# A change to a kernel

A Trainium2 kernel in raw Bass. Each change is traced through the code before it is run; then its result is given, and at the end why.

## The inputs

From the reference program:

~~~python
D_MODEL = 1024
BATCH = 1
SEQ = 256
DEPTH = 2
DEC_BATCH = 8
DEC_SEQ = 4
PAST_LEN = 2048
PAGE_SIZE = 128
RET_HEADS = 4
RET_DK = 64
RET_DV = 128
ML_HEADS = 4
ML_DH = 128
CONV_W = 4
RW_HEADS = 8
RW_DH = 64
RW_LORA_W = 64
RW_LORA_A = 64
RW_LORA_G = 128
RET_W = RET_HEADS * RET_DV
ML_W = ML_HEADS * ML_DH
RW_W = RW_HEADS * RW_DH
BRANCH_W = RET_W
N_BRANCH = 3
RW_COLS = 3 * RW_W + RW_LORA_W + RW_LORA_A + RW_LORA_G
IN_SPLITS = (RET_HEADS * RET_DK, RET_HEADS * RET_DK, RET_W, RET_W,
             ML_W, ML_W, ML_HEADS, ML_HEADS, ML_W,
             RW_COLS, N_BRANCH * D_MODEL)
RW_SPLITS = (RW_W, RW_W, RW_W, RW_LORA_W, RW_LORA_A, RW_LORA_G)
N_IN = sum(IN_SPLITS)
D_FF = 2816
N_EXPERTS = 8
TOP_K = 2
D_FF_EXPERT = 1408
N_DENSE = (DEPTH + 1) // 2
N_MOE = DEPTH // 2
CHUNK = 128
NORM_EPS = 1e-6
GN_EPS = 1e-5
RW_GN_EPS = 64e-5
ROPE_BASE = 10000.0
RW_DECAY_SCALE = 0.606531
kernel_name = 'hybrid_retention_mlstm_rwkv7_moe_step'
~~~

The reference program's inputs, by name, type and shape:

~~~text
x_prompt: float32 [1, 256, 1024]
x_sample: float32 [8, 4, 1024]
state_ret: float32 [2, 8, 4, 64, 128]
state_mlstm_C: float32 [2, 8, 4, 128, 128]
state_mlstm_n: float32 [2, 8, 4, 128]
state_mlstm_m: float32 [2, 8, 4]
state_mlstm_conv: float32 [2, 8, 3, 512]
state_rwkv: float32 [2, 8, 8, 64, 64]
state_rwkv_shift: float32 [2, 8, 1792]
norm_mix: float32 [2, 1024]
w_in: float32 [2, 1024, 7944]
ret_gn: float32 [2, 512]
ml_conv_w: float32 [2, 4, 512]
ml_conv_b: float32 [2, 512]
ml_wq: float32 [2, 4, 128, 128]
ml_wk: float32 [2, 4, 128, 128]
ml_bi: float32 [2, 4]
ml_bf: float32 [2, 4]
ml_gn: float32 [2, 512]
ml_skip: float32 [2, 512]
rw_mu: float32 [2, 1792]
rw_w0: float32 [2, 512]
rw_w2: float32 [2, 64, 512]
rw_a0: float32 [2, 512]
rw_a2: float32 [2, 64, 512]
rw_g2: float32 [2, 128, 512]
rw_kk: float32 [2, 512]
rw_ka: float32 [2, 512]
rw_rk: float32 [2, 512]
rw_gn_w: float32 [2, 512]
rw_gn_b: float32 [2, 512]
w_branch: float32 [2, 3, 512, 1024]
w_out: float32 [2, 1024, 1024]
norm_ffn: float32 [2, 1024]
ffn_w_gate: float32 [1, 1024, 2816]
ffn_w_up: float32 [1, 1024, 2816]
ffn_w_down: float32 [1, 2816, 1024]
moe_router: float32 [1, 1024, 8]
moe_w_gate: float32 [1, 8, 1024, 1408]
moe_w_up: float32 [1, 8, 1024, 1408]
moe_w_down: float32 [1, 8, 1408, 1024]
final_norm: float32 [1024]
~~~

## The kernel

This version passes the check below. Parts that the changes do not touch are left out, as marked.

~~~python
from contextlib import ExitStack
import concourse.bass as bass
import numpy as np
from concourse import mybir
F32 = mybir.dt.float32
ACT = mybir.ActivationFunctionType
ALU = mybir.AluOpType
AX_X = mybir.AxisListType.X
P = 128
DEPTH = 2
D = 1024
KT = D // P
TP, SB, ST = 256, 8, 4
TS = SB * ST
T = TP + TS
PAST = 2048
NH = 4
DK = 64
# ... lines 19 to 21 left out
XPAD = CONV - 1
XW = XPAD + TP + SB * (XPAD + ST)
FT = 11
NE = 8
# ... lines 26 to 28 left out
MAXEXTRA = (2 * T - 1) // MB
DOWN = [[f] for f in range(7)] + [[7, 8], [9, 10]]
DSL = len(DOWN)
CH = 64
NC = TP // CH + 1
NP4 = 4
NU = NC * NP4
# ... lines 36 to 41 left out
LEVELS = (2, 4, 8, 16, 32)
LEVEL_GROUPS = [3 if m < ST else 2 for m in LEVELS]
NJOIN = sum(LEVEL_GROUPS)
# ... lines 45 to 60 left out
CON = {}
# ... lines 62 to 67 left out
    CON[_n] = _at
    _at += _w
NCON = _at
# ... lines 71 to 79 left out
    half = DK // 2
# ... lines 81 to 83 left out
    same = (r[:, None] // DK == r[None, :] // DK)
# ... lines 85 to 106 left out
    put("ident64", np.tile(np.eye(CH), (2, 1)))
    def join(m):
        return np.where((t[:, None] // m + 1 == t[None, :] // m) & (t[:, None] // (2 * m) == t[None, :] // (2 * m)), -1.0, 0.0)
    put("join0", np.tile(join(1), (2, 1)))
    put("join0t", np.tile(join(1).T, (2, 1)))
# ... lines 112 to 132 left out
PLAN_N = 2 * (NE + MAXEXTRA + 1) + 1
# ... lines 134 to 150 left out
    first = np.zeros(PLAN_N)
# ... lines 152 to 168 left out
    def __init__(self, sem, per_layer=1):
        self.sem, self.per = sem, per_layer
    def __call__(self, layer, k=1):
        return self.sem, layer * self.per + k
class Part:
    def __init__(self, whole, offset):
        self.sem, self.whole, self.offset = whole.sem, whole, offset
    def __call__(self, layer, k=1):
        return self.whole(layer, self.offset + k)
# ... lines 178 to 191 left out
        per = [0] * RING
# ... lines 193 to 196 left out
    def after(self, passes, turns, padded=0):
# ... lines 198 to 210 left out
    first = 0
# ... lines 212 to 227 left out
def build(nc, a, o):
    with ExitStack() as ctx:
        def sb(name, shape):
            return ctx.enter_context(nc.sbuf_tensor(name, shape, F32))
        def sig(name, per_layer=1):
            return Signal(ctx.enter_context(nc.semaphore(name)), per_layer)
        ps = ctx.enter_context(nc.psum_tensor("ps", [P, 8, 512], F32))
# ... lines 235 to 239 left out
        con = sb("con", [P, NCON])
# ... lines 241 to 255 left out
        def at(start, *dims):
            n = int(np.prod(dims))
            assert start + n <= ARENA, (start, dims)
            v = arena[:, start:start + n]
            if len(dims) == 2:
                v = v.rearrange("p (a b) -> p a b", a=dims[0])
            if len(dims) == 3:
                v = v.rearrange("p (a b c) -> p a b c", a=dims[0], b=dims[1])
            if len(dims) == 4:
                v = v.rearrange("p (a b c d) -> p a b c d", a=dims[0], b=dims[1], c=dims[2])
            return v
        def C(name, w, rows=P, off=0):
            return con[0:rows, CON[name] + off:CON[name] + off + w]
# ... lines 269 to 317 left out
        BK = at(17982, NP4, NC, 2 * CH)
        KR = at(20542, NP4, NC, 2 * CH)
        UV = at(23102, NC, 512)
# ... lines 321 to 337 stand in the diff
        hid = at(7000, FT, T)
# ... lines 339 to 358 left out
        slot_ld = [sig(f"slot_loaded{s}") for s in range(RING)]
        slot_fr = [sig(f"slab_used{s}") for s in range(RING)]
        ld_head, ld_con, ld_x, ld_lw, ld_hist = sig("ld_head"), sig("ld_con"), sig("ld_x"), sig("ld_lw"), sig("ld_hist")
        ld_c0, ld_n0, ld_ret, ld_rw = sig("ld_c0"), sig("ld_n0"), sig("ld_ret"), sig("ld_rw")
        st_ml, st_small, st_ret, st_rw, st_y = sig("st_ml"), sig("st_small"), sig("st_ret"), sig("st_rw"), sig("st_y")
        dch, ach = sig("vector_chain"), sig("scalar_chain")
        nm_sq, nm_ms, nm_root, nm_xn = sig("nm_sq", 8), sig("nm_ms"), sig("nm_root"), sig("nm_xn", 8)
        proj, evac = sig("proj", NPROJ), sig("evac", NG)
        pads = sig("pads")
        conv_acc, xc_ok = sig("conv_acc"), sig("xc_ok")
        gate_v, gate_s = sig("gate_rows_vector", 2), sig("gate_rows_scalar", 3)
        u_abs, lf_ok = Part(gate_v, 0), Part(gate_v, 1)
        u_exp, gr_ok, er_ok = Part(gate_s, 0), Part(gate_s, 1), Part(gate_s, 2)
# ... lines 372 to 382 left out
        r_sp, r_spe, r_kb, r_ss, r_ssa = sig("r_sp"), sig("r_spe"), sig("r_kb", 8), sig("r_ss", 8), sig("r_ssa", 8)
# ... lines 384 to 403 stand in the diff
        g_done, s_done, h_done = sig("g_done"), sig("s_done"), sig("h_done")
        y_done = sig("y_done")
        rt_p, rt_v = sig("route_tensor", 3), sig("route_vector", 5)
        rt_lg, rt_pos, rt_ct = Part(rt_p, 0), Part(rt_p, 1), Part(rt_p, 2)
        rt_e, rt_sel, rt_cb, rt_cr, plan_ok = (Part(rt_v, k) for k in range(5))
# ... lines 409 to 417 left out
        TOK = ((0, P), (P, P), (TP, TS))
        block = ctx.enter_context(nc.Block())
        @block.sync
        def _(sp):
# ... lines 422 to 428 left out
            sp.dma_start(con[:, 0:CON_HEAD], a["con"][:, 0:CON_HEAD]).then_inc(ld_head.sem, 16)
# ... lines 430 to 441 left out
                        sp.dma_start(con[:, CON_HEAD:], a["con"][:, CON_HEAD:]).then_inc(ld_con.sem, 16)
# ... lines 443 to 477 left out
        def _(pe):
# ... lines 479 to 633 left out
            def retention_values(l, h):
# ... lines 635 to 645 left out
                mm(ps[:, bank, P:TP], rvt[:, 1, P * h:P * h + P], w[:, TP:TP + P], start=False, stop=False,
                   skip_group_check=True)
                mm(ps[:, bank, TP:T], rvt[0:TS, 2, P * h:P * h + P], w[0:TS, TP + P:PW], start=False, stop=False,
                   skip_group_check=True)
# ... lines 650 to 673 left out
            def rwkv_prepare(l):
# ... lines 675 to 698 left out
                for c in range(NC):
                    w = CH if c < NC - 1 else TS
                    for j in range(4):
                        last = pe.transpose(ps[0:w, 2 + c % 2, P * j:P * j + P], zs[:, 8 + j, CH * c:CH * c + w],
                                            C("ident", P))
                    last.then_inc(w_vt.sem, 1)
                    if 1 <= c < NC - 1:
# ... lines 706 to 851 stand in the diff
# ... lines 852 to 863 left out
            def fill(l, products):
                for _ in range(products):
                    u, k = filled[0] // PRODUCTS, filled[0] % PRODUCTS
                    if k == 0:
                        filled[1] = slab(turns)
                        if u == 0:
                            pe.wait_ge(*evac(l, NG))
                        else:
                            pe.wait_ge(*u_sig(l, u))
                    if k == KT:
                        if u % KT == 0:
                            pe.wait_ge(*hn_y(l, 1 + u // KT))
                        if u > 0:
                            pe.wait_ge(*u_add(l, u))
                    if k < KT:
                        unit_gate(l, filled[1], 0, k, k + 1)
                    else:
                        unit_branch(filled[1], 1, (y_ml, y_ret)[u // KT], k - KT, k - KT + 1)
                    filled[0] = (filled[0] + 1) % (PRODUCTS * NEARLY_DONE)
# ... lines 883 to 1027 left out
            for l in range(DEPTH):
# ... lines 1029 to 1055 left out
                fill(l, 60)
                rwkv_prepare(l)
# ... lines 1058 to 1065 stand in the diff
                head_norm(3 * l + 2, rw_o, rw_sq, C("cent64", P), C("ones64", P))
# ... lines 1067 to 1075 left out
        def _(act):
# ... lines 1077 to 1079 left out
            def link(ins):
                links[0] += 1
                ins.then_inc(ach.sem, 1)
# ... lines 1083 to 1089 stand in the diff
                    if n % 2 == 1:
                        act.wait_ge(*x_mix(n // 2, k + 1))
                    elif n == 2:
                        act.wait_ge(y_done.sem, CREDIT_Y + KT * (NDENSE - 1) + k + 1)
                    elif n > 2:
# ... lines 1095 to 1099 left out
            def projections(l, first, end):
                for n in range(first, end):
# ... lines 1102 to 1111 left out
                    if kind == "mx":
                        A(mxp[:, j, XPAD:XPAD + TP], src[:, 0:TP], ACT.Copy)
                        dst = mxp[:, j, XPAD + TP:].rearrange("p (b t) -> p b t", b=SB)[:, :, XPAD:]
                        last = A(dst, seq4(src[:, TP:T]), ACT.Copy)
                    elif kind == "zrw":
                        A(z[:, j, 1:1 + TP], src[:, 0:TP], ACT.Copy)
                        dst = z[:, j, 1 + TP:].rearrange("p (b t) -> p b t", b=SB)[:, :, 1:]
# ... lines 1119 to 1123 left out
                    elif kind in ("mv", "rv"):
                        m = TOK[part][1]
                        dst = (mvt if kind == "mv" else rvt)[0:m, part, 256 * piece:256 * piece + 256]
# ... lines 1127 to 1179 left out
            def retention(l):
                for h in range(NH):
                    act.wait_ge(*r_o(l, h + 1))
                    A(ret_o[:, h, :], ps[:, 6 + h % 2, 0:T], ACT.Copy).then_inc(r_oe.sem, 1)
                    projections(l, AT_RET + h, AT_RET + h + 1)
                act.wait_ge(*r_sp(l))
                A(Sp_ret, ps[:, 4, 0:256], ACT.Copy).then_inc(r_spe.sem, 1)
            def rwkv_prepare(l):
# ... lines 1188 to 1191 left out
                act.wait_ge(st_ret.sem, 32 * (l + 1))
# ... lines 1193 to 1212 left out
                unit_gates(l, "bonus", 1)
# ... lines 1214 to 1259 stand in the diff
                    if u >= 2:
# ... lines 1261 to 1276 left out
            def gathered(n):
                act.wait_ge(ga_p.sem, n * 2 + 1)
                A(xg[:, 0:4, :], ps[:, 4, :].rearrange("p (k n) -> p k n", k=4), ACT.Copy).then_inc(ga_a.sem, 1)
            def experts():
                act.wait_ge(*rt_e(0))
                A(ex, ex, ACT.Exp).then_inc(rt_ex.sem, 1)
                for n in (0, 2, 4):
                    act.wait_ge(xt_p.sem, n + 1)
                    m = TOK[n // 2][1]
                    A(xt[0:m, n // 2, 0:512], ps[0:m, n, :], ACT.Copy).then_inc(xt_a.sem, 1)
                gathered(0)
                for e in range(NE):
                    act.wait_ge(rt_bc.sem, 2 * e + 1)
                    A(comb[:, e, :], ps[:, e % 2, 0:T], ACT.Copy).then_inc(rt_cbe.sem, 1)
# ... lines 1291 to 1334 left out
        def _(dve):
            turns = Turns()
            links = [0]
            TT, TSC, STT = dve.tensor_tensor, dve.tensor_scalar, dve.scalar_tensor_tensor
            MUL, ADD, SUB, MAX, MIN = ALU.mult, ALU.add, ALU.subtract, ALU.max, ALU.min
            def link(ins):
                links[0] += 1
                ins.then_inc(dch.sem, 1)
                dve.wait_ge(dch.sem, links[0])
            def mid(ap, n):
                return ap.unsqueeze(1).broadcast_to([ap.shape[0], n, ap.shape[1]])
            def end(ap, n):
                return ap.unsqueeze(len(ap.shape)).broadcast_to(list(ap.shape) + [n])
# ... lines 1348 to 1526 left out
            def rwkv_prepare(l):
# ... lines 1528 to 1568 left out
                dve.wait_ge(st_ret.sem, 32 * (l + 1))
# ... lines 1570 to 1572 left out
                unit_sums(l, "bonus", 0, 1)
                link(TSC(rw_lw, rw_lw, -RW_DECAY, None, MUL))
                for j in range(4):
                    last = dve.tensor_tensor_scan(rw_e1[:, j, :], C("reset64", T), rw_lw[:, j, :], 0.0, MUL, ADD)
# ... lines 1577 to 1583 stand in the diff
                def blocks(dst, q, x, y):
                    for j in range(NP4):
                        out = dst[:, j, 0:NC - 1, CH * q:CH * q + CH]
# ... lines 1587 to 1595 left out
                dve.sem_inc(w_pre.sem, 1)
                unit_sums(l, "pre")
            def rwkv_gram(l):
                for c in range(NC):
                    mask = C("gram_p" if c < NC - 1 else "gram_s", P)
                    for p in range(2):
                        n = 2 * c + p
                        dve.wait_ge(*w_g1(l, n + 1))
                        TT(G[:, c, p, :].rearrange("p (j e) -> p j e", j=4),
# ... lines 1605 to 1634 stand in the diff
            def rwkv_invert(l):
                for m in range(len(LEVELS)):
                    for g in range(LEVEL_GROUPS[m]):
                        n = min(8, NU - 8 * g)
                        us = slice(8 * g, 8 * g + n)
                        dve.wait_ge(*w_p(l, join(m, g)))
                        src = ps[:, 5 + g, 0:CH * n].rearrange("p (a b) -> p a b", a=n)
# ... lines 1642 to 1680 stand in the diff
                        dve.wait_ge(*w_st(l, b - 1))
                    TSC(KBm[b % 2], BKt[:, NC - 1, :], C("bmask2", 1, P, b), None, MUL).then_inc(w_kb.sem, 1)
                    if b > 0:
                        rwkv_update(l, b - 1)
                rwkv_update(l, SB - 1)
# ... lines 1686 to 1694 stand in the diff
                link(last)
                for j in range(4):
                    last = STT(rw_o[:, j, :], rw_o[:, j, :], V(l, "gn_b", j), rw_bv[:, j, :], ADD, ADD)
                last.then_inc(hn_y.sem, 1)
                dve.wait_ge(*hn_y(l, 3))
                TT(y_rw[:, :, :], rw_o, rw_g, MUL).then_inc(rw_y.sem, 1)
            def unit_sums(l, place, first=0, end=None):
                for u in units_at(place, PRODUCTS)[first:end]:
                    s, used = turns.take()
                    dve.wait_ge(*u_sig(l, u + 1))
                    dve.wait_ge(slot_fr[s].sem, used + 1)
                    g, m = gate[:, u % 2, :], mixed[:, u % KT, :]
                    TT(m if u < KT else g, ps[:, 1, 0:T], g, MUL).then_inc(u_mul.sem, 1)
                    dve.wait_ge(*u_mul(l, u + 1))
                    if u < KT:
                        dve.sem_inc(u_add.sem, 1)
                    else:
                        TT(m, m, g, ADD).then_inc(u_add.sem, 1)
# ... lines 1713 to 1777 left out
                dve.tensor_copy(draft[0:1, :], PCON("first", PLAN_N, 1))
# ... lines 1779 to 1888 left out
        def _(pool):
            for l in range(DEPTH):
# ... lines 1891 to 1895 left out
                pool.dma_start(C0, a["C"][l]).then_inc(ld_c0.sem, 16)
                pool.dma_start(n0, a["n"][l]).then_inc(ld_n0.sem, 16)
                pool.wait_ge(*co_ok(l))
                pool.dma_start(o["conv"][l], conv_out[:, :, :]).then_inc(st_small.sem, 16)
                pool.wait_ge(*ml_out(l))
                pool.wait_ge(*ml_cpe(l))
                pool.dma_start(o["m"][l], m_out[:, :]).then_inc(st_ml.sem, 16)
                pool.dma_start(o["n"][l], n_out[:, :]).then_inc(st_ml.sem, 16)
                pool.dma_start(o["C_p"][l], Cp).then_inc(st_ml.sem, 16)
                pool.dma_start(o["C_s"][l], C0).then_inc(st_ml.sem, 16)
# ... lines 1906 to 1909 left out
                pool.dma_start(o["ret_p"][l], Sp_ret).then_inc(st_ret.sem, 16)
                pool.wait_ge(*r_ssa(l, 8))
                pool.dma_start(o["ret_s"][l], S0_ret).then_inc(st_ret.sem, 16)
# ... lines 1913 to 1935 stand in the diff
# ... lines 1936 to 1938 left out
    tiles = lambda v: v.reshape(v.shape[0], -1, P).transpose(0, 2, 1)
    x = _np.concatenate([f["x_prompt"].reshape(TP, D), f["x_sample"].reshape(TS, D)], 0)
    arrays = {"x": x.reshape(T, KT, P).transpose(2, 1, 0)}
    con, dec = shape_constants()
# ... lines 1943 to 1958 left out
    first = {"rq": 0, "rk": 256, "rv": 512, "rg": 1024, "mx": 1536, "mv": 2048, "mo": 2568, "zrw": 3080}
# ... lines 1960 to 1962 left out
    for n, (kind, j) in enumerate(EARLY + UNITS + OUTS):
        if kind == "unit":
            c0 = 4872 + j[0] * D + j[1] * P
# ... lines 1966 to 1970 left out
        else:
            c0 = first[kind] + 256 * j
            mix[:, n] = w_in[..., c0:c0 + 256].reshape(DEPTH, P, SLOT)
    arrays["mix"] = mix
    half = lambda w, ax: _np.stack(_np.split(w[0], 2, ax))
# ... lines 1976 to 1982 left out
    for k, tiles in enumerate(DOWN):
# ... lines 1984 to 1994 left out
    rw = _np.zeros((DEPTH, 2, DK, SB, NP4, 2, DK), _np.float32)
# ... lines 1996 to 2020 left out
    def heads(v, n):
        v = v.reshape(DEPTH, 2, DK, n, NP4, 2, DK)
        v = _np.stack([v[:, p, :, :, :, p, :] for p in range(2)], 1)
        return v.transpose(0, 3, 4, 1, 5, 2).reshape(DEPTH, n, 2 * NP4, DK, DK)
    rw_p, rw_s = heads(r["rw_p"], 1), heads(r["rw_s"], SB)
# ... lines 2026 to 2028 left out
~~~

## The check

Each version is built for the chip and then run in the instruction-level simulator with its race detector on. The run must end, and the outputs must be finite and agree with the reference within bounds. A version can fail by a data race, a semaphore race, a deadlock, NaN or inf, wrong values, a read of memory that it has not written, or a refusal by the build. The simulator fills memory that was never written with NaN and refuses most reads of bytes that still belong to an earlier tile.

## Change 1, to the kernel above

~~~diff
--- before.py
+++ after.py
@@ -321,17 +321,16 @@
         PL = at(25662, NP4, 4 + SB)
         rw_o = at(25710, 4, T)
         G = at(0, NC, 2, NP4 * P)
-        XT = at(5120, NU, 2 * CH)
-        Abd = at(7680, NU, P)
-        Xbd = at(10240, NU, P)
-        Xc = at(12800, NU, CH)
-        Yc = at(14080, NU, CH)
-        BKt = at(7680, NC, 512)
-        S0bd = at(10240, SB, NP4, P)
-        Sbd = at(14336, NP4, P)
-        Rn = at(14848, 512)
-        CX = at(15360, NP4, 2, TS)
-        KBm = [at(14848, 512), at(5120, 512)]
+        BKt = at(5120, NC, 512)
+        A = at(7680, NU, CH)
+        Xt = at(8960, NU, CH)
+        Xc = at(10240, NU, CH)
+        Yc = at(11520, NU, CH)
+        S0_rw = at(12800, SB, NP4, CH)
+        S_rw = at(14848, NP4, CH)
+        Rn = at(15104, NP4, CH)
+        KBm = [at(7680, 512), at(8192, 512)]
+        KRm = at(11520, NP4, SB * (TS + ST))
         rw_sq = at(0, 4, T)
         gates = at(1200, 4, T)
         y_rw = at(5700, 4, T)
@@ -384,20 +383,18 @@
         w_zs, w_thl, w_lora, w_lorae = sig("w_zs"), sig("w_thl"), sig("w_lora", 12), sig("w_lorae", 12)
         w_sq, w_ss, w_rk, w_bo = sig("w_sq"), sig("w_ss", 4), sig("w_rk"), sig("w_bo", 4)
         w_ssq, w_F, w_E, w_vt, w_vte = sig("w_ssq", 4), sig("w_F"), sig("w_E"), sig("w_vt", 5), sig("w_vte", 5)
-        w_pre, w_sz, w_zero, rw_y, w_ob = sig("w_pre"), sig("w_sz"), sig("w_zero", 6), sig("rw_y"), sig("w_ob", 5)
-        w_zuv, w_zab = Part(w_zero, 0), Part(w_zero, 4)
-        w_g1, w_g1e, w_g2, w_g2e = sig("w_g1", 10), sig("w_g1e", 10), sig("w_g2", 6), sig("w_g2e", 6)
+        w_pre, w_zuv, rw_y, w_ob = sig("w_pre"), sig("w_zero", 3), sig("rw_y"), sig("w_ob", 5)
+        w_g1, w_g1e, w_g2, w_g2e = sig("w_g1", 10), sig("w_g1e", 10), sig("w_g2", 3), sig("w_g2e", 3)
         w_x0 = sig("w_x0")
         w_y, w_ye, w_p, w_pe, w_t, w_te = (sig("w_y", NJOIN), sig("w_ye", NJOIN), sig("w_p", NJOIN), sig("w_pe", NJOIN),
-                                           sig("w_t", 16), sig("w_te", 8))
+                                           sig("w_t", 8), sig("w_te", 4))
         def join(m, g):
             return sum(LEVEL_GROUPS[:m]) + g + 1
-        w_to = sig("w_to", 8)
-        w_xt, w_bt, w_bte = sig("w_xt", 2), sig("w_bt", 5), sig("w_bte", 5)
-        w_r, w_rn, w_u, w_ue, w_s, w_su, w_oc = (sig("w_r", 5), sig("w_rn", 5), sig("w_u", 5), sig("w_ue", 5),
-                                                 sig("w_s", 4), sig("w_su", 4), sig("w_oc", 5))
-        w_oe = sig("w_oe", 5)
-        w_cx, w_cxe, w_ct = sig("w_cx"), sig("w_cxe"), sig("w_ct")
+        w_to = sig("w_to", 4)
+        w_bt, w_bte = sig("w_bt", 5), sig("w_bte", 5)
+        w_r, w_rn, w_u, w_ue, w_s, w_su = (sig("w_r", 5), sig("w_rn", 5), sig("w_u", 5), sig("w_ue", 5),
+                                           sig("w_s", 4), sig("w_su", 4))
+        w_oe, w_km = sig("w_oe", 5), sig("w_km")
         w_kb, w_st, w_sta = sig("w_kb", 8), sig("w_st", 8), sig("w_sta", 8)
         u_gate, u_sig, u_mul, u_add = sig("unit_gate", 24), sig("unit_sigmoid", 24), sig("unit_product", 24), sig("unit_sum", 24)
         f_out, x_mix = sig("f_out", 4), sig("x_mix", 8)
@@ -706,146 +703,148 @@
                         pe.wait_ge(*w_vte(l, c))
                 fill(l, 12)
                 pe.wait_ge(*w_vte(l, 5))
+            def half(q):
+                return slice(CH * q, CH * q + CH)
             def rwkv_gram(l):
                 pe.wait_ge(*w_pre(l))
                 for c in range(NC):
-                    for p in range(2):
-                        n, r = 2 * c + p, slice(CH * p, CH * p + CH)
-                        if n >= 4:
-                            pe.wait_ge(*w_g1e(l, n - 3))
+                    n = 2 * c
+                    if n >= 4:
+                        pe.wait_ge(*w_g1e(l, n - 2))
+                    for j in range(NP4):
+                        for q in range(2):
+                            last = mm(ps[:, 2 + (n + q) % 4, P * j:P * j + P], BK[half(q), j, c, :], KR[half(q), j, c, :],
+                                      start=True, stop=True)
+                            if j == NP4 - 1:
+                                last.then_inc(w_g1.sem, 1)
+                    if n >= 4:
+                        fill(l, 2)
+                for n in range(3):
+                    if n == 2:
+                        pe.wait_ge(*w_g2e(l, 1))
+                    for c in range(2 * n, min(2 * n + 2, NC)):
                         for j in range(NP4):
-                            last = mm(ps[:, 2 + n % 4, P * j:P * j + P], BK[r, j, c, :], KR[r, j, c, :],
-                                      start=True, stop=True)
-                        last.then_inc(w_g1.sem, 1)
-                        if n >= 4:
-                            fill(l, 1)
-                for n in range(6):
-                    p, c0 = n % 2, 2 * (n // 2)
-                    r = slice(CH * p, CH * p + CH)
-                    if n >= 2:
-                        pe.wait_ge(*w_g2e(l, n - 1))
-                    for c in range(c0, min(c0 + 2, NC)):
-                        for j in range(NP4):
-                            at_ = 256 * (c - c0) + CH * j
-                            last = mm(ps[r, 6 + n % 2, at_:at_ + CH], KR[r, j, c, 0:CH], BK[r, j, c, 0:CH],
-                                      start=True, stop=True)
+                            for q in range(2):
+                                at_ = 256 * (c - 2 * n) + CH * j
+                                last = mm(ps[half(q), 6 + n % 2, at_:at_ + CH], KR[half(q), j, c, 0:CH],
+                                          BK[half(q), j, c, 0:CH], start=True, stop=True)
                     last.then_inc(w_g2.sem, 1)
                 fill(l, 24)
             def rwkv_invert(l):
                 pe.wait_ge(*w_x0(l))
-                pe.wait_ge(*w_g2e(l, 6))
+                pe.wait_ge(*w_g2e(l, 3))
                 pe.wait_ge(*w_g1e(l, 10))
+                def pairs(out, left, right, g):
+                    for u in range(8 * g, min(8 * g + 8, NU)):
+                        for q in range(2):
+                            last = mm(ps[half(q), out, CH * (u - 8 * g):CH * (u - 8 * g) + CH], left[half(q), u, :],
+                                      right(q, u), start=True, stop=True)
+                    return last
+                for g in range(LEVEL_GROUPS[0]):
+                    pairs(2 + g, A, lambda q, u: Xc[half(q), u, :], g).then_inc(w_y.sem, 1)
                 for m in range(len(LEVELS)):
                     for g in range(LEVEL_GROUPS[m]):
-                        us = range(8 * g, min(8 * g + 8, NU))
-                        if m > 0:
-                            pe.wait_ge(*(w_te(l, 2 * m - 1), w_to(l, 2 * m - 1))[g])
-                        for u in us:
-                            last = mm(ps[:, 2 + g, CH * (u - 8 * g):CH * (u - 8 * g) + CH], Abd[:, u, :], Xc[:, u, :],
-                                      start=True, stop=True)
-                        last.then_inc(w_y.sem, 1)
-                    for g in range(LEVEL_GROUPS[m]):
-                        us = range(8 * g, min(8 * g + 8, NU))
                         pe.wait_ge(*w_ye(l, join(m, g)))
                         if m > 0:
-                            pe.wait_ge(*w_to(l, 2 * m))
-                            pe.wait_ge(*w_te(l, 2 * m))
-                        for u in us:
-                            last = mm(ps[:, 5 + g, CH * (u - 8 * g):CH * (u - 8 * g) + CH], Xbd[:, u, :],
-                                      Yc[:, u, :], start=True, stop=True)
-                        last.then_inc(w_p.sem, 1)
-                    if m < len(LEVELS) - 1:
-                        for q in range(4):
-                            pe.wait_ge(*w_pe(l, join(m, q // 2)))
-                            for k in range(4):
-                                u = 4 * q + k
-                                last = pe.transpose(ps[0:CH, 2 + q, P * k:P * k + P], Xc[:, u, :],
-                                                    C("ident", P))
-                            last.then_inc(w_t.sem, 1)
+                            pe.wait_ge(*(w_te, w_to)[g](l, m))
+                        pairs(5 + g, Xt, lambda q, u: Yc[half(q), u, :], g).then_inc(w_p.sem, 1)
+                    if m == len(LEVELS) - 1:
+                        continue
+                    for g in range(2):
+                        pe.wait_ge(*w_pe(l, join(m, g)))
+                        if m == 0 and g == 1:
+                            pe.wait_ge(*w_pe(l, join(0, 2)))
+                        pairs((4, 7)[g], Xc, lambda q, u: C("ident64", CH, P)[half(q), :], g).then_inc(w_t.sem, 1)
+                        pairs(2 + g, A, lambda q, u: Xc[half(q), u, :], g).then_inc(w_y.sem, 1)
             def rwkv_tokens(l):
                 fill(l, 2)
                 pe.wait_ge(*w_pe(l, NJOIN))
+                pe.wait_ge(*w_te(l, 4))
                 for c in range(NC):
                     for j in range(NP4):
                         last = pe.transpose(ps[:, 2 + c, P * j:P * j + P], BK[:, j, c, :], C("ident", P))
                     last.then_inc(w_bt.sem, 1)
             def head_cols(h):
                 return slice(CH * h, CH * h + CH)
-            def sample_old_state(l, j0):
-                if j0 == 0:
-                    pe.wait_ge(ld_rw.sem, 16 * (l + 1))
-                for j in (j0, j0 + 1):
+            def heads():
+                return [(j, q) for j in range(NP4) for q in range(2)]
+            def rwkv_rest(l, c):
+                for j, q in heads():
+                    last = mm(ps[half(q), 2, CH * j:CH * j + CH], G[CH:P, c, q, P * j:P * j + CH],
+                              UV[CH:P, c, head_cols(2 * j + q)], start=(j == 0), stop=False, skip_group_check=True)
+                if c == NC - 1:
+                    pe.wait_ge(*w_km(l))
+                    pe.wait_ge(ld_rw.sem, 32 * (l + 1))
                     for b in range(SB):
-                        dst = ps[:, 7, :].rearrange("p (j q n) -> p j q n", j=8, q=2)[:, j, :, ST * b:ST * b + ST]
-                        src = KR[:, j, NC - 1, :].rearrange("p (q n) -> p q n", q=2)[:, :, ST * b:ST * b + ST]
-                        last = mm(dst, S0bd[:, b, j, :], src, start=True, stop=True)
-                    if j == 3:
-                        last.then_inc(w_cx.sem, 1)
-                    fill(l, 1)
-            def rwkv_chunk(l, c):
-                sample = c == NC - 1
-                if c == 0:
-                    pe.wait_ge(*w_xt(l, 2))
-                    pe.wait_ge(*w_bte(l, 5))
-                    pe.wait_ge(*w_sz(l))
-                for h in range(2 * NP4):
-                    j, p = h // 2, h % 2
-                    last = mm(ps[0:CH, 2, head_cols(h)], G[:, c, p, P * j:P * j + CH], UV[:, c, head_cols(h)],
-                              start=(h == 0), stop=False, skip_group_check=True)
-                if not sample:
-                    if c > 0:
-                        pe.wait_ge(*w_su(l, c))
-                    for j in range(NP4):
-                        last = mm(ps[0:CH, 2, P * j:P * j + P], KR[:, j, c, 0:CH], Sbd[:, j, :], start=False,
-                                  stop=(j == NP4 - 1), skip_group_check=True)
+                        for j, q in heads():
+                            last = mm(ps[CH * q:CH * q + TS, 2, CH * j:CH * j + CH], KRm[half(q), j, TS * b:TS * b + TS],
+                                      S0_rw[half(q), b, j, :], start=False, stop=(b == SB - 1), skip_group_check=True)
+                elif c > 0:
+                    pe.wait_ge(*w_su(l, c))
+                    for j, q in heads():
+                        last = mm(ps[half(q), 2, CH * j:CH * j + CH], KR[half(q), j, c, 0:CH], S_rw[half(q), j, :],
+                                  start=False, stop=True, skip_group_check=True)
                 last.then_inc(w_r.sem, 1)
+            def rwkv_old(l, c):
                 obank = 5 + c % 2
                 if c >= 2:
                     pe.wait_ge(*w_oe(l, c - 1))
-                if sample:
-                    pe.wait_ge(*w_cxe(l))
-                    for j in range(NP4):
-                        last = pe.transpose(ps[0:TS, 7, P * j:P * j + P], CX[:, j, 0, :], C("ident", P))
-                    last.then_inc(w_ct.sem, 1)
-                else:
-                    for j in range(NP4):
-                        last = mm(ps[:, obank, CH * j:CH * j + CH], Sbd[:, j, :], KR[:, j, c, CH:2 * CH],
-                                  start=(j == 0), stop=False, skip_group_check=True)
-                    last.then_inc(w_oc.sem, 1)
+                if c == NC - 1:
+                    for b in range(SB):
+                        for j, q in heads():
+                            at_ = CH * j + ST * b
+                            mm(ps[half(q), obank, at_:at_ + ST], S0_rw[half(q), b, j, :],
+                               KR[half(q), j, c, CH + ST * b:CH + ST * b + ST], start=(b == 0 and j == 0), stop=False,
+                               skip_group_check=True)
+                elif c > 0:
+                    for j, q in heads():
+                        mm(ps[half(q), obank, CH * j:CH * j + CH], S_rw[half(q), j, :], KR[half(q), j, c, CH:P],
+                           start=(j == 0), stop=False, skip_group_check=True)
+            def rwkv_solve(l, c):
                 pe.wait_ge(*w_rn(l, c + 1))
-                for h in range(2 * NP4):
-                    j, p = h // 2, h % 2
-                    last = mm(ps[0:CH, 3, head_cols(h)], XT[0:CH, NP4 * c + j, CH * p:CH * p + CH],
-                              Rn[0:CH, head_cols(h)], start=True, stop=True)
+                for j, q in heads():
+                    last = mm(ps[0:CH, 3 + q, CH * j:CH * j + CH], Xc[half(q), NP4 * c + j, :], Rn[half(q), j, :],
+                              start=True, stop=True)
                 last.then_inc(w_u.sem, 1)
-                if c < NC - 2:
-                    fill(l, 2)
-                if c == NC - 2:
-                    sample_old_state(l, 0)
-                pe.wait_ge(*w_ue(l, c + 1))
-                if not sample:
-                    for j in range(NP4):
-                        last = mm(ps[:, 4, P * j:P * j + P], BKt[:, c, P * j:P * j + P], UV[:, c, P * j:P * j + P],
-                                  start=True, stop=True)
-                    last.then_inc(w_s.sem, 1)
-                for h in range(2 * NP4):
-                    j, p = h // 2, h % 2
-                    last = mm(ps[CH * p:CH * p + CH, obank, CH * j:CH * j + CH], UV[:, c, head_cols(h)],
-                              G[:, c, p, P * j + CH:P * j + P], start=(sample and h < 2), stop=True,
+            def rwkv_new(l, c):
+                w = TS if c == NC - 1 else CH
+                for j, q in heads():
+                    last = mm(ps[half(q), 5 + c % 2, CH * j:CH * j + w], UV[:, c, head_cols(2 * j + q)],
+                              G[:, c, q, P * j + CH:P * j + CH + w], start=(c == 0 and j == 0), stop=True,
                               skip_group_check=True)
                 last.then_inc(w_ob.sem, 1)
-                if c < NC - 2:
-                    fill(l, 3)
-                if c == NC - 2:
-                    sample_old_state(l, 2)
+            def rwkv_chunks(l):
+                pe.wait_ge(*w_bte(l, 5))
+                rwkv_rest(l, 0)
+                for c in range(NC - 1):
+                    rwkv_old(l, c)
+                    rwkv_solve(l, c)
+                    fill(l, 2)
+                    if c == NC - 2:
+                        rwkv_rest(l, NC - 1)
+                    pe.wait_ge(*w_ue(l, c + 1))
+                    for j, q in heads():
+                        last = mm(ps[half(q), 7, CH * j:CH * j + CH], BKt[:, c, P * j + CH * q:P * j + CH * q + CH],
+                                  UV[:, c, head_cols(2 * j + q)], start=True, stop=True)
+                    last.then_inc(w_s.sem, 1)
+                    rwkv_new(l, c)
+                    if c < NC - 2:
+                        fill(l, 3)
+                        rwkv_rest(l, c + 1)
+                rwkv_old(l, NC - 1)
+                rwkv_solve(l, NC - 1)
+                fill(l, 2)
+                pe.wait_ge(*w_ue(l, NC))
+                rwkv_new(l, NC - 1)
             def rwkv_sample_state(l):
                 for b in range(SB):
                     pe.wait_ge(*w_kb(l, b + 1))
                     if b >= 2:
                         pe.wait_ge(*w_sta(l, b - 1))
-                    for j in range(NP4):
-                        last = mm(ps[:, 3 + b % 2, P * j:P * j + P], KBm[b % 2][:, P * j:P * j + P],
-                                  UV[:, NC - 1, P * j:P * j + P], start=True, stop=True)
+                    for j, q in heads():
+                        last = mm(ps[half(q), 3 + b % 2, CH * j:CH * j + CH],
+                                  KBm[b % 2][:, P * j + CH * q:P * j + CH * q + CH],
+                                  UV[:, NC - 1, head_cols(2 * j + q)], start=True, stop=True)
                     last.then_inc(w_st.sem, 1)
                     fill(l, 2 if b < 3 else 1)
             def unit_gate(l, s, bank, k0, k1):
@@ -1058,8 +1057,7 @@
                 rwkv_gram(l)
                 rwkv_invert(l)
                 rwkv_tokens(l)
-                for c in range(NC):
-                    rwkv_chunk(l, c)
+                rwkv_chunks(l)
                 rwkv_sample_state(l)
                 pe.wait_ge(*w_oe(l, 5))
                 pe.wait_ge(*w_sta(l, 8))
@@ -1083,7 +1081,7 @@
                 act.wait_ge(ach.sem, links[0])
             def norm(n, npass=None):
                 if n % 2 == 1:
-                    act.wait_ge(st_rw.sem, 32 * (n // 2 + 1))
+                    act.wait_ge(st_rw.sem, 64 * (n // 2 + 1))
                 if n == 0:
                     act.wait_ge(ld_x.sem, 16)
                 for k in range(KT):
@@ -1214,46 +1212,48 @@
                 for c in range(NC):
                     act.wait_ge(*w_vt(l, c + 1))
                     if c == 0:
-                        act.wait_ge(*w_zuv(l, 4))
+                        act.wait_ge(*w_zuv(l, 3))
                     w = CH if c < NC - 1 else TS
                     A(UV[CH:CH + w, c, :], ps[0:w, 2 + c % 2, :], ACT.Copy).then_inc(w_vte.sem, 1)
                 unit_gates(l, "pre")
             def rwkv_invert(l):
-                for m in range(len(LEVELS)):
-                    for g in range(LEVEL_GROUPS[m]):
-                        n = min(8, NU - 8 * g)
-                        act.wait_ge(*w_y(l, join(m, g)))
-                        A(Yc[:, 8 * g:8 * g + n, :], ps[:, 2 + g, 0:CH * n].rearrange("p (a b) -> p a b", a=n),
-                          ACT.Copy).then_inc(w_ye.sem, 1)
-                    if m < len(LEVELS) - 1:
-                        for q in (0, 2):
-                            act.wait_ge(*w_t(l, 4 * m + q + 1))
-                            src = ps[0:CH, 2 + q, :].rearrange("p (a b) -> p a b", a=4)
-                            A(Xbd[0:CH, 4 * q:4 * q + 4, 0:CH], src[:, :, 0:CH], ACT.Copy)
-                            A(Xbd[CH:P, 4 * q:4 * q + 4, CH:P], src[:, :, CH:P], ACT.Copy).then_inc(w_te.sem, 1)
+                act.wait_ge(*w_pre(l))
+                for q in range(2):
+                    r = slice(CH * q, CH * q + CH)
+                    act.dma_start(S0_rw[r], a["rw"][l, r, :, :, CH * q:CH * q + CH]).then_inc(ld_rw.sem, 16)
+                def evacuate(m, g):
+                    n = min(8, NU - 8 * g)
+                    act.wait_ge(*w_y(l, join(m, g)))
+                    A(Yc[:, 8 * g:8 * g + n, :], ps[:, 2 + g, 0:CH * n].rearrange("p (a b) -> p a b", a=n),
+                      ACT.Copy).then_inc(w_ye.sem, 1)
+                for g in range(LEVEL_GROUPS[0]):
+                    evacuate(0, g)
+                for m in range(len(LEVELS) - 1):
+                    act.wait_ge(*w_t(l, 2 * m + 1))
+                    A(Xt[:, 0:8, :], ps[:, 4, :].rearrange("p (a b) -> p a b", a=8), ACT.Copy).then_inc(w_te.sem, 1)
+                    for g in range(LEVEL_GROUPS[m + 1]):
+                        evacuate(m + 1, g)
                 unit_gates(l, "tokens")
-                act.wait_ge(*w_pe(l, NJOIN))
-                A(XT[0:CH, :, 0:CH], Xc[0:CH, :, :], ACT.Copy).then_inc(w_xt.sem, 1)
                 for c in range(NC):
                     act.wait_ge(*w_bt(l, c + 1))
                     A(BKt[:, c, :], ps[:, 2 + c, :], ACT.Copy).then_inc(w_bte.sem, 1)
-                    if c == 0:
-                        act.wait_ge(*w_xt(l, 2))
-                        act.dma_start(S0bd, a["rw"][l]).then_inc(ld_rw.sem, 16)
             def rwkv_chunks(l):
                 for c in range(NC):
-                    if c == NC - 1:
-                        act.wait_ge(*w_cx(l))
-                        A(CX, ps[:, 7, 0:256].rearrange("p (j q n) -> p j q n", j=4, q=2), ACT.Copy)\
-                            .then_inc(w_cxe.sem, 1)
                     act.wait_ge(*w_u(l, c + 1))
-                    A(UV[0:CH, c, :], ps[0:CH, 3, :], ACT.Copy).then_inc(w_ue.sem, 1)
+                    A(UV[0:CH, c, :].rearrange("p (j q v) -> p q j v", j=NP4, q=2),
+                      ps[0:CH, 3:5, 0:256].rearrange("p q (j v) -> p q j v", j=NP4), ACT.Copy).then_inc(w_ue.sem, 1)
+                    w = CH if c < NC - 1 else TS
+                    act.wait_ge(*w_ob(l, c + 1))
+                    A(rw_o[:, :, CH * c:CH * c + w],
+                      ps[:, 5 + c % 2, 0:256].rearrange("p (a b) -> p a b", a=4)[:, :, 0:w], ACT.Copy)\
+                        .then_inc(w_oe.sem, 1)
                     if c < NC - 1:
-                        act.wait_ge(*w_ob(l, c + 1))
-                        A(rw_o[:, :, CH * c:CH * c + CH],
-                          ps[:, 5 + c % 2, 0:256].rearrange("p (a b) -> p a b", a=4), ACT.Copy).then_inc(w_oe.sem, 1)
                         unit_gates(l, f"chunk{c}")
                 unit_gates(l, "samples")
+                act.wait_ge(*w_sta(l, 8))
+                for q in range(2):
+                    r = slice(CH * q, CH * q + CH)
+                    act.dma_start(o["rw_s"][l, r, :, :, CH * q:CH * q + CH], S0_rw[r]).then_inc(st_rw.sem, 16)
             def unit_gates(l, place, first=0, end=None):
                 for u in units_at(place, KT)[first:end]:
                     act.wait_ge(*u_gate(l, u + 1))
@@ -1577,7 +1577,7 @@
                 link(last)
                 TT(rw_e2, rw_e1, rw_lw, SUB).then_inc(w_F.sem, 1)
                 dve.wait_ge(*w_F(l))
-                dve.wait_ge(*w_zuv(l, 4))
+                dve.wait_ge(*w_zuv(l, 3))
                 link(TT(rw_a, rw_a, rw_kk, MUL))
                 unit_sums(l, "bonus", 1)
                 dve.wait_ge(*w_E(l))
@@ -1605,30 +1605,22 @@
                            ps[:, 2 + n % 4, :].rearrange("p (j e) -> p j e", j=4), mid(mask, 4), MUL)\
                             .then_inc(w_g1e.sem, 1)
                 unit_sums(l, "gram")
-                dve.wait_ge(*w_zab(l, 2))
-                for n in range(6):
-                    p, c0 = n % 2, 2 * (n // 2)
-                    r = slice(CH * p, CH * p + CH)
+                for n in range(3):
+                    us = slice(8 * n, min(8 * n + 8, NU))
+                    w = us.stop - us.start
                     dve.wait_ge(*w_g2(l, n + 1))
-                    for c in range(c0, min(c0 + 2, NC)):
-                        src = ps[r, 6 + n % 2, 256 * (c - c0):256 * (c - c0) + 256].rearrange("p (j e) -> p j e", j=4)
-                        mask = con[r, CON["a_p" if c < NC - 1 else "a_s"]:][:, 0:CH]
-                        last = TT(Abd[r, 4 * c:4 * c + 4, CH * p:CH * p + CH], src, mid(mask, 4), MUL)
-                    last.then_inc(w_g2e.sem, 1)
-                dve.wait_ge(*w_g2e(l, 6))
-                for p in range(2):
-                    r = slice(CH * p, CH * p + CH)
-                    m0_, m0t = con[0:CH, CON["join0"]:][:, 0:CH], con[r, CON["join0t"]:][:, 0:CH]
+                    TT(A[:, us, :], ps[:, 6 + n % 2, 0:CH * w].rearrange("p (j e) -> p j e", j=w),
+                       mid(C("a_p" if n < 2 else "a_s", CH), w), MUL).then_inc(w_g2e.sem, 1)
+                dve.wait_ge(*w_g2e(l, 3))
+                for q in range(2):
                     for c in range(NC):
-                        TT(Xc[r, 4 * c:4 * c + 4, :],
-                           G[0:CH, c, p, :].rearrange("p (j e) -> p j e", j=4)[:, :, 0:CH], mid(m0_, 4), MUL)
-                    dg = slice(CH * p, CH * p + CH)
-                    link(TT(Xbd[r, :, dg], Abd[r, :, dg], mid(m0t, NU), MUL))
-                    if p == 1:
-                        unit_sums(l, "first", 0, 1)
-                    eye = con[r, CON["ident64"]:][:, 0:CH]
-                    TT(Xc[r, :, :], Xc[r, :, :], mid(eye, NU), ADD)
-                    last = TT(Xbd[r, :, dg], Xbd[r, :, dg], mid(eye, NU), ADD)
+                        last = TT(Xc[CH * q:CH * q + CH, 4 * c:4 * c + 4, :],
+                                  G[0:CH, c, q, :].rearrange("p (j e) -> p j e", j=4)[:, :, 0:CH],
+                                  mid(C("join0", CH, CH), 4), MUL)
+                link(TT(Xt, A, mid(C("join0t", CH), NU), MUL))
+                unit_sums(l, "first", 0, 1)
+                TT(Xc, Xc, mid(C("ident64", CH), NU), ADD)
+                last = TT(Xt, Xt, mid(C("ident64", CH), NU), ADD)
                 last.then_inc(w_x0.sem, 1)
                 dve.wait_ge(*w_x0(l))
                 unit_sums(l, "first", 1)
@@ -1642,39 +1634,25 @@
                         link(TT(Yc[:, us, :], src, mid(C("joins", CH, P, CH * m), n), MUL))
                         TT(Xc[:, us, :], Xc[:, us, :], Yc[:, us, :], ADD).then_inc(w_pe.sem, 1)
                     if m < len(LEVELS) - 1:
-                        for q in (1, 3):
-                            dve.wait_ge(*w_t(l, 4 * m + q + 1))
-                            src = ps[0:CH, 2 + q, :].rearrange("p (a b) -> p a b", a=4)
-                            dve.tensor_copy(Xbd[0:CH, 4 * q:4 * q + 4, 0:CH], src[:, :, 0:CH])
-                            dve.tensor_copy(Xbd[CH:P, 4 * q:4 * q + 4, CH:P], src[:, :, CH:P]).then_inc(w_to.sem, 1)
+                        dve.wait_ge(*w_t(l, 2 * m + 2))
+                        dve.tensor_copy(Xt[:, 8:16, :], ps[:, 7, :].rearrange("p (a b) -> p a b", a=8)).then_inc(w_to.sem, 1)
                 unit_sums(l, "tokens")
                 dve.wait_ge(*w_pe(l, NJOIN))
-                dve.tensor_copy(XT[0:CH, :, CH:P], Xc[CH:P, :, :]).then_inc(w_xt.sem, 1)
-                dve.memset(Sbd, 0.0).then_inc(w_sz.sem, 1)
-                dve.wait_ge(*w_sz(l))
+                link(dve.memset(KRm, 0.0))
+                dve.tensor_copy(KRm.rearrange("p j (b x) -> p j b x", b=SB)[:, :, :, 0:ST],
+                                KR[:, :, NC - 1, 0:TS].rearrange("p j (b x) -> p j b x", b=SB)).then_inc(w_km.sem, 1)
             def rwkv_chunks(l):
                 for c in range(NC):
                     dve.wait_ge(*w_r(l, c + 1))
+                    TSC(Rn, ps[:, 2, 0:256].rearrange("p (j e) -> p j e", j=NP4), -1.0, None, MUL)\
+                        .then_inc(w_rn.sem, 1)
                     if c == NC - 1:
-                        link(TSC(Rn[0:CH, :], ps[0:CH, 2, :], -1.0, None, MUL))
-                        dve.wait_ge(*w_ct(l))
-                        TT(Rn[0:TS, :], Rn[0:TS, :], ps[0:TS, 7, :], SUB).then_inc(w_rn.sem, 1)
-                        dve.wait_ge(*w_ob(l, c + 1))
-                        dve.wait_ge(*w_cxe(l))
-                        src = ps[:, 5 + c % 2, 0:256].rearrange("p (a b) -> p a b", a=4)[:, :, 0:TS]
-                        TT(rw_o[:, :, TP:T], src, CX[:, :, 1, :], ADD).then_inc(w_oe.sem, 1)
                         continue
-                    TSC(Rn[0:CH, :], ps[0:CH, 2, :], -1.0, None, MUL).then_inc(w_rn.sem, 1)
                     dve.wait_ge(*w_s(l, c + 1))
-                    for p in range(2):
-                        r, dg = slice(CH * p, CH * p + CH), slice(CH * p, CH * p + CH)
-                        src = ps[r, 4, :].rearrange("p (j e) -> p j e", j=4)[:, :, dg]
-                        last = TT(Sbd[r, :, dg], Sbd[r, :, dg], src, ADD)
-                    link(last)
-                    for p in range(2):
-                        r, dg = slice(CH * p, CH * p + CH), slice(CH * p, CH * p + CH)
-                        last = TT(Sbd[r, :, dg], Sbd[r, :, dg], end(PL[r, :, c], CH), MUL)
-                    last.then_inc(w_su.sem, 1)
+                    src = ps[:, 7, 0:256].rearrange("p (j e) -> p j e", j=NP4)
+                    if c > 0:
+                        link(TT(S_rw, S_rw, src, ADD))
+                    TT(S_rw, src if c == 0 else S_rw, end(PL[:, :, c], CH), MUL).then_inc(w_su.sem, 1)
                     unit_sums(l, f"chunk{c}")
                 for b in range(SB):
                     if b >= 2:
@@ -1686,9 +1664,9 @@
                 unit_sums(l, "samples")
             def rwkv_update(l, b):
                 dve.wait_ge(*w_st(l, b + 1))
-                src = ps[:, 3 + b % 2, :].rearrange("p (j e) -> p j e", j=4)
-                link(TT(S0bd[:, b, :, :], S0bd[:, b, :, :], src, ADD))
-                TT(S0bd[:, b, :, :], S0bd[:, b, :, :], end(PL[:, :, 4 + b], P), MUL).then_inc(w_sta.sem, 1)
+                src = ps[:, 3 + b % 2, 0:256].rearrange("p (j e) -> p j e", j=4)
+                link(TT(S0_rw[:, b, :, :], S0_rw[:, b, :, :], src, ADD))
+                TT(S0_rw[:, b, :, :], S0_rw[:, b, :, :], end(PL[:, :, 4 + b], CH), MUL).then_inc(w_sta.sem, 1)
             def rwkv_finish(l):
                 for j in range(4):
                     last = STT(rw_o[:, j, :], rw_o[:, j, :], V(l, "gn_w", j), rw_sq[:, j, :], MUL, MUL)
@@ -1913,23 +1891,18 @@
                 pool.wait_ge(*hn_y(l, 2))
                 pool.wait_ge(st_ml.sem, 64 * (l + 1))
                 pool.wait_ge(st_ret.sem, 32 * (l + 1))
-                pool.memset(UV[0:CH, :, :], 0.0).then_inc(w_zuv.sem, 1)
-                pool.wait_ge(*w_zuv(l, 1))
                 pool.memset(UV[CH:P, NC - 1, :], 0.0).then_inc(w_zuv.sem, 1)
                 for k, t in enumerate((BK, KR)):
-                    pool.wait_ge(*w_zuv(l, 2 + k))
+                    pool.wait_ge(*w_zuv(l, 1 + k))
                     v = t[:, :, NC - 1, :].rearrange("p j (q s) -> p j q s", q=2)[:, :, :, TS:]
                     pool.memset(v, 0.0).then_inc(w_zuv.sem, 1)
                 pool.wait_ge(*so_ok(l))
                 pool.dma_start(o["shift"][l], shift_out[:, :, :]).then_inc(st_small.sem, 16)
-                pool.wait_ge(*w_pre(l))
-                pool.memset(Abd, 0.0).then_inc(w_zab.sem, 1)
-                pool.memset(Xbd, 0.0).then_inc(w_zab.sem, 1)
                 pool.wait_ge(*w_su(l, 4))
-                pool.dma_start(o["rw_p"][l], Sbd).then_inc(st_rw.sem, 16)
-                pool.wait_ge(*w_sta(l, 8))
-                pool.dma_start(o["rw_s"][l], S0bd).then_inc(st_rw.sem, 16)
-            for s, n in ((st_small, 32), (st_ml, 64), (st_ret, 32), (st_rw, 32)):
+                for q in range(2):
+                    r = slice(CH * q, CH * q + CH)
+                    pool.dma_start(o["rw_p"][l, r, :, CH * q:CH * q + CH], S_rw[r]).then_inc(st_rw.sem, 16)
+            for s, n in ((st_small, 32), (st_ml, 64), (st_ret, 32), (st_rw, 64)):
                 pool.wait_ge(s.sem, n * DEPTH)
 def kernel(**inputs):
     import numpy as _np
~~~

### Trace

1. Hunks in order.
- Arena: block-diagonal buffers become half-packed. BKt 5120, A 7680, Xt 8960, Xc 10240, Yc 11520, S0_rw 12800, S_rw 14848, Rn 15104, KBm 7680/8192, KRm 11520.
- Signals: `w_zuv` 3, `w_g2` 3, `w_t` 8, `w_te`/`w_to` 4, new `w_km`; the CX group, `w_oc`, `w_xt` and `w_sz` go.
- TensorE: gram, invert, tokens, then `rwkv_rest/old/solve/new/chunks`, with the `fill` calls moved.
- ScalarE: S0 load and store, fewer evacuations. VectorE: A/Xt/Xc, KRm, S_rw. Pool: one UV memset left, two half stores. `st_rw` counts 64.

2. Space. BKt is 5·512=2560, ending at 7680. A, Xt, Xc and Yc are 20·64=1280 each, ending at 12800. S0_rw is 2048, ending at 14848; S_rw and Rn, 256 each, end at 15360. KRm is 4·288=1152, ending at 12672. KBm ends at 8704, inside dead A. KRm overlays Yc only after `dve.wait_ge(*w_pe(l, NJOIN))`. The occupants of 12800 up at `w_pre` are in left-out lines.

3. Gram. n=8 reuses banks 2 and 3 and waits `w_g1e(l, 6)`, which is trips n=4,5: right. For g2, n=2 reuses bank 6 after `w_g2e(l, 1)`. A covers units 0-7, 8-15 and 16-19, the last under `a_s`. Masks hold both halves, as the old `con[r, ...]` use shows.

4. Invert. Groups are [3,2,2,2,2] and NJOIN=11. At m=0 the y banks are 2,3,4 and the p banks 5,6,7. Does the transpose into bank 4 hit unread y? All three `w_ye` were waited. Bank 7 at g=1 waits `w_pe(l, join(0, 2))`. At m=1 the p product waits `w_te`/`w_to` count 1; at m=4, count 4. ScalarE overwrites Xt[0:8] after `w_t(2m+1)`, issued after all p products of level m, and matmuls complete in program order. Closed.

5. UV. The memset of UV[0:CH] is gone. `rwkv_rest` reads UV[CH:P] only. State and output products read all rows after `w_ue`, whose copy fills 2·4·64=512 columns on 64 rows, sample chunk included. Pool's waits are 1 and 2, and readers wait 3, matching three memsets. Closed.

6. KRm. Token block b sits at 36b and window b starts at 32b, so it appears at offset 4b. For b=7 it is 252-255 in window 224-255; neighbours fall outside. Product K·S0 then has the old transposed CX shape, and -1 is applied to the sum. The value holds.

7. PSUM bits. The bank-2 start at j=0 for each q clears that q's quadrants; later columns overwrite, then accumulate. Output banks: c=0 starts in `rwkv_new`, later chunks in `rwkv_old`. Sample columns 64j..64j+31 are all written by eight b blocks. In `rwkv_rest` the G product runs on row tile 64 and the next S_rw product on row tile 0 into the same bank and quadrants. The Trainium skill's PSUM page says writes from different row tiles into one bank and quadrant can collide when concurrent. This is a possible hazard, not certain in simulation.

8. State. c=0 writes S_rw from PSUM without reading it. At c=1 the reader waits `w_su(l, 1)`, and VectorE's own read follows `w_r`, which depends on it. Bank 7 is reused after `w_su`. Rn is rewritten after `w_r(c+2)`, issued behind solve(c). Closed.

9. DMA counts. `ld_rw` gets 2·16=32 per layer; PE waits 32(l+1). `st_rw` gets 4·16=64. Off-diagonal output halves are unwritten, but the host's `v[:, p, ..., p, :]` takes only the diagonal.

10. Fills. Old counts: gram 6 then 24, tokens 2, chunks 5,5,5, chunk 3 four (two `sample_old_state` calls, two fills each), samples 2+2+2+1·5=11. New counts: gram 3·2=6, 24, 2, then 5,5,5, chunk 3 only `fill(l, 2)`, then `fill(l, 2)` after `rwkv_solve(l, NC - 1)`, samples 11. The total is equal, but two products move behind solve(4). The hunks leave the place table behind `units_at` unchanged. Does that matter?

11. Alignment. The counter wraps modulo `PRODUCTS * NEARLY_DONE`. A unit is 8 gate products plus, by four branch tiles, 4 more: 12. The table and PRODUCTS are in left-out lines. With the last visible fill ending the layer's cycle, positions relative to a multiple of 12 are: samples start at -11, which is +1; old chunk 3 runs from -3 to +1. So a unit (14, if 16 units) completes on chunk 3's third product. Formerly that was in `sample_old_state(l, 2)`, ahead of chunk 4. Now the first two products reach only -1, and the completing one is in the fill after solve(4).

12. Could the table place that unit's sum in "samples" instead? The fill with `k == KT` for the next unit waits `u_add(l, u)`. Eight products past the boundary, its ninth falls in sample b=4, since samples begin at +1 and run 2,2,2,1,1. VectorE does `unit_sums(l, "samples")` only after the b loop, which needs later `w_st`. The old kernel would have hung. So the passing table must sum this unit at "chunk3".

13. Run it. VectorE at c=3 finishes `w_su(4)` and enters `unit_sums(l, "chunk3")`. It waits `slot_fr[s]` at used+1, the signal "slab_used" that the unit's products release. PE passes `rwkv_new(l, 3)` and `rwkv_old(l, 4)`; `w_oe(l, 3)` arrives. In `rwkv_solve(l, 4)` it stands at `pe.wait_ge(*w_rn(l, 5))`. That increment is VectorE's c=4 `TSC(Rn...)`, behind the blocked unit sum. The fill finishing the unit stands behind PE's wait. Neither can move, on any schedule.

14. ScalarE offers no escape: it can reach `w_u(l, 5)`, but that needs solve(4). Its gate at product 8 of the unit was served in chunk 2, so it is not part of the cycle.

15. Ranking. The PE/VectorE cycle in layer 0's last chunk is reached on every schedule, given the inferred alignment. The row-tile hazard in bank 2 is earlier but only possible. The forecast is a deadlock, with the hidden product table as the remaining uncertainty.

Verdict before the run: it deadlocks (chance of passing: 24 in 100).

### Result

The version failed with a data race.

~~~text
PsumBankConflict: PSUM bank conflict (core 0): PE WRITE(ps) and the earlier PE WRITE(ps) both use PSUM bank 2, partitions 0-31, and nothing orders them: the earlier instruction is PE instruction #1446 and engine PE is only synchronized with PE instructions through #1428. PSUM collision: two Tensor Engine matmuls from different row tiles (stationary operands at SBUF partitions 64 and 0, tiling mode 64x64) write the same PSUM bank quadrant (partitions 0-63 and 0-63) without ordering. The PE array runs different row tiles of one tiling mode concurrently; on trn2 this is NRT error 1004 (PSUM_COLLISION) at 4 or more fp32 columns per matmul and silently wrong sums at 1-2 columns.
Prior Instruction I-2404 :  PE Matmult out=[dt.float32@ps_set+1216:[[4096, 64], [1, 64]]] in=[dt.float32@arena_set+1745598:[[26900, 64], [1, 64]], dt.float32@arena_set+1723008:[[26900, 64], [1, 64]]] start_tensor_calc=False stop_tensor_calc=False tile_size=(64, 64) tile_position=(64, 0) 
Current Instruction I-2407 :  PE Matmult wait:S[w_su]>=1 out=[dt.float32@ps_set+1024:[[4096, 64], [1, 64]]] in=[dt.float32@arena_set+14848:[[26900, 64], [1, 64]], dt.float32@arena_set+20670:[[26900, 64], [1, 64]]] start_tensor_calc=False stop_tensor_calc=True tile_size=(64, 64) tile_position=(0, 0) 
~~~

## Trying a fix

Step 7 found it: I-2404 is the G product (tile row 64), I-2407 the S_rw product (row 0), both into bank 2; the sample S0_rw products repeat it. A completion wait can part them. The likely deadlock of steps 10-13 is mended too, by restoring fill order.

~~~diff
--- before.py
+++ after.py
@@ -395,5 +395,5 @@
         w_r, w_rn, w_u, w_ue, w_s, w_su = (sig("w_r", 5), sig("w_rn", 5), sig("w_u", 5), sig("w_ue", 5),
                                            sig("w_s", 4), sig("w_su", 4))
-        w_oe, w_km = sig("w_oe", 5), sig("w_km")
+        w_oe, w_km, w_rg = sig("w_oe", 5), sig("w_km"), sig("w_rg", 4)
         w_kb, w_st, w_sta = sig("w_kb", 8), sig("w_st", 8), sig("w_sta", 8)
         u_gate, u_sig, u_mul, u_add = sig("unit_gate", 24), sig("unit_sigmoid", 24), sig("unit_product", 24), sig("unit_sum", 24)
@@ -773,4 +773,7 @@
                     last = mm(ps[half(q), 2, CH * j:CH * j + CH], G[CH:P, c, q, P * j:P * j + CH],
                               UV[CH:P, c, head_cols(2 * j + q)], start=(j == 0), stop=False, skip_group_check=True)
+                if c > 0:
+                    last.then_inc(w_rg.sem, 1)
+                    pe.wait_ge(*w_rg(l, c))
                 if c == NC - 1:
                     pe.wait_ge(*w_km(l))
@@ -832,7 +835,7 @@
                         fill(l, 3)
                         rwkv_rest(l, c + 1)
+                fill(l, 2)
                 rwkv_old(l, NC - 1)
                 rwkv_solve(l, NC - 1)
-                fill(l, 2)
                 pe.wait_ge(*w_ue(l, NC))
                 rwkv_new(l, NC - 1)
~~~

The last G product signals completion and TensorE waits for it before changing row tile, four times per layer, chunks 1 to 4. Later products keep each row tile in its own quadrants. The two moved products run after rwkv_new(l, 3), before the w_rn(l, 5) wait, as in the passing kernel, and totals stay equal. One semaphore is added where several went. Left-out lines and the untested sample chunk remain the risk. Chance of passing: 77 in 100.

The patched version stopped with an error in the simulator.

~~~text
RuntimeError: Attempt to update semaphore #120 st_rw but it's being used by a software dma
~~~

### A second try, on top of the first

The bank 2 conflict is gone and a second fault that it hid now shows. The simulator refuses an update of st_rw because a software DMA already uses it. The change split the final-state stores over two queues. Pool still issues the two rw_p halves, which are software DMAs, after w_su(l, 4), while ScalarE now issues the two rw_s halves, hardware DMAs, after w_sta(l, 8). All four add 16 to the same st_rw. Before the change Pool issued both stores. The ScalarE lines set this off. A repair must keep each DMA semaphore to one kind of issuer. Moving the rw_s halves back to Pool does so and leaves the count of 64, the wait in norm and the closing wait as they stand. The loads on ld_rw all come from ScalarE.

~~~diff
--- before.py
+++ after.py
@@ -1254,8 +1254,4 @@
                         unit_gates(l, f"chunk{c}")
                 unit_gates(l, "samples")
-                act.wait_ge(*w_sta(l, 8))
-                for q in range(2):
-                    r = slice(CH * q, CH * q + CH)
-                    act.dma_start(o["rw_s"][l, r, :, :, CH * q:CH * q + CH], S0_rw[r]).then_inc(st_rw.sem, 16)
             def unit_gates(l, place, first=0, end=None):
                 for u in units_at(place, KT)[first:end]:
@@ -1906,4 +1902,8 @@
                     r = slice(CH * q, CH * q + CH)
                     pool.dma_start(o["rw_p"][l, r, :, CH * q:CH * q + CH], S_rw[r]).then_inc(st_rw.sem, 16)
+                pool.wait_ge(*w_sta(l, 8))
+                for q in range(2):
+                    r = slice(CH * q, CH * q + CH)
+                    pool.dma_start(o["rw_s"][l, r, :, :, CH * q:CH * q + CH], S0_rw[r]).then_inc(st_rw.sem, 16)
             for s, n in ((st_small, 32), (st_ml, 64), (st_ret, 32), (st_rw, 64)):
                 pool.wait_ge(s.sem, n * DEPTH)
~~~

Every increment of st_rw now comes from Pool's software DMAs, so the refusal cannot recur. The total stays 4 times 16 per layer, and Pool waits for w_sta(l, 8) before reading S0_rw, as the passing kernel did before its store. ScalarE loses a wait that the kernel before the change never had. What remains is layer 1, the reuse of the arena there, and the values themselves, none of them shown yet by a run. Chance of passing: 80 in 100.

The patched version passed the check.

The patched version passed in the simulator and was not run on a chip. The wait on `w_rg` cures the clash; it also holds back the q=1 products. Storing `rw_s` from ScalarE is given up. Moving the fills rested on left-out lines and was not tested alone. That the sample `S0_rw` products repeat the clash was not shown by a run: the message names a pair in chunk 1 in tiling mode 64x64, and the stationary `KRm` slices are 32 columns wide. "Later products keep each row tile in its own quadrants" is false of `rwkv_solve`: both row tiles write partitions 0-63, in banks 3 and 4.

## Why change 1 failed

The rule comes from the message and from the PSUM page of the Trainium skill: different row tiles of one tiling mode may not write one bank quadrant unordered. Different columns do not help. The `w_su` wait before the second product is fed by the previous chunk's state product, so it covers no G product of its own chunk.

Before the change these lines were protected by full-height products, on a zeroed UV and a block-diagonal `Sbd`, so no pair of row tiles existed.

A chip is exposed too: the page gives error 1004 at 4 or more columns, and these products write 64. Whether the two overlap on a given execution is not run.

The second fault has its own rule, which the simulator's refusal gives: a semaphore in use by a software DMA may not be updated from elsewhere. Pool's DMAs are software ones and ScalarE's are hardware ones, so a total of 64 that adds up is not enough; the issuers must also be of one kind.

The trace in hindsight. Step 7 reached the cause: "row tile 64 and the next S_rw product on row tile 0 into the same bank and quadrants". It then called this "a possible hazard, not certain in simulation", and step 15 ranked it below the deadlock. The check refuses accesses that nothing orders, whether or not they overlap in time. The lines that lack the wait were printed, as was the pair's place in chunk 1, before the supposed hang in chunk 3. Step 7 did not say that with `S_rw` only q=0 clashes: for q=1 both products use row tile 64.

Step 9 counted the increments of `st_rw` rightly but did not ask who issues them. Step 1 had listed the store on ScalarE and the two half stores on Pool, so the second fault was in view.

The fill counts of step 10 recount correctly, but the cycle in step 13 rests on an inferred alignment and an unseen table, so "on any schedule" was too strong. No run tested it: the failing version stopped before that point, and the patched version already had its second `fill(l, 2)` ahead of `rwkv_solve(l, NC - 1)`.

To carry over. When full-height matmuls are split into 64-row halves, list the row tile, bank and quadrants of each product that writes the same bank. Writes from two row tiles of one tiling mode to one quadrant of one bank, with no wait or explicit drain that covers the earlier product, count as a certain failure of this check. When a DMA moves to another engine, list the issuers of its semaphore as well as the count.
